# A change to a kernel

A Trainium2 kernel in Tile. Each change is traced through the code before it is run; then its result is given, and at the end why.

## The inputs

From the reference program:

~~~python
D_MODEL = 1024
BATCH = 1
SEQ = 2048
DEPTH = 1
CHUNK = 64
ATT_HEADS = 8
ATT_HEAD_DIM = 64
ATT_WIDTH = ATT_HEADS * ATT_HEAD_DIM
N_PREV_CHUNKS = 8
BAND_CHUNKS = N_PREV_CHUNKS + 1
REL_CLIP = 256
SSD_HEAD_DIM = 64
SSD_WIDTH = D_MODEL
SSD_HEADS = SSD_WIDTH // SSD_HEAD_DIM
SSD_GROUPS = 2
SSD_STATE = 128
SSD_CONV = 4
SSD_CHUNK = CHUNK
CONV_DIM = SSD_WIDTH + 2 * SSD_GROUPS * SSD_STATE
MIX_WIDTH = ATT_WIDTH + SSD_WIDTH
IN_PROJ = 3 * ATT_WIDTH + SSD_WIDTH + CONV_DIM + SSD_HEADS
SPLITS = [ATT_WIDTH, 2 * ATT_WIDTH, 3 * ATT_WIDTH,
          3 * ATT_WIDTH + SSD_WIDTH,
          3 * ATT_WIDTH + SSD_WIDTH + CONV_DIM]
D_FF = 4 * D_MODEL
EPS = 1e-5
kernel_name = "hymba_chunkattn_ssd_sqrelu_block"
_drawn_inputs = setup_inputs
def setup_inputs(seed: int = 0) -> dict:
    key = jax.random.key(seed)
    ks = jax.random.split(key, 16)
    f32 = jnp.float32
    x = jax.random.normal(ks[0], (BATCH, SEQ, D_MODEL), f32)
    norm_mix_w = 1.0 + 0.05 * jax.random.normal(ks[1], (DEPTH, D_MODEL), f32)
    w_in = jax.random.normal(ks[2], (DEPTH, D_MODEL, IN_PROJ), f32) * D_MODEL ** -0.5
    rel_bias = 0.1 * jax.random.normal(ks[3], (DEPTH, 2 * REL_CLIP + 1, ATT_HEADS), f32)
    conv_w = jax.random.normal(ks[4], (DEPTH, SSD_CONV, CONV_DIM), f32) * SSD_CONV ** -0.5
    conv_b = 0.01 * jax.random.normal(ks[5], (DEPTH, CONV_DIM), f32)
    dt0 = jnp.exp(jax.random.uniform(ks[6], (DEPTH, SSD_HEADS), f32,
                                     minval=np.log(1e-3), maxval=np.log(1e-1)))
    dt_bias = dt0 + jnp.log(-jnp.expm1(-dt0))
    a_log = jnp.log(jax.random.uniform(ks[7], (DEPTH, SSD_HEADS), f32, minval=1.0, maxval=16.0))
    d_skip = 1.0 + 0.1 * jax.random.normal(ks[8], (DEPTH, SSD_HEADS), f32)
    ssd_norm_w = 1.0 + 0.05 * jax.random.normal(ks[9], (DEPTH, SSD_WIDTH), f32)
    w_out = jax.random.normal(ks[10], (DEPTH, MIX_WIDTH, D_MODEL), f32) * MIX_WIDTH ** -0.5
    norm_mlp_w = 1.0 + 0.05 * jax.random.normal(ks[11], (DEPTH, D_MODEL), f32)
    w_ff1 = jax.random.normal(ks[12], (DEPTH, D_MODEL, D_FF), f32) * D_MODEL ** -0.5
    w_ff2 = jax.random.normal(ks[13], (DEPTH, D_FF, D_MODEL), f32) * D_FF ** -0.5
    norm_final_w = 1.0 + 0.05 * jax.random.normal(ks[14], (D_MODEL,), f32)
    return {"x": x, "norm_mix_w": norm_mix_w, "w_in": w_in, "rel_bias": rel_bias,
            "conv_w": conv_w, "conv_b": conv_b, "dt_bias": dt_bias, "a_log": a_log,
            "d_skip": d_skip, "ssd_norm_w": ssd_norm_w, "w_out": w_out,
            "norm_mlp_w": norm_mlp_w, "w_ff1": w_ff1, "w_ff2": w_ff2,
            "norm_final_w": norm_final_w}
def setup_inputs(seed=0):
    import zlib
    import numpy as np
    out = dict(_drawn_inputs(seed))
    spreads = {}
    factors = {'rel_bias': 8.0, 'conv_b': 5.615}
    for name, (base, spread) in spreads.items():
        noise = np.random.default_rng([zlib.crc32(name.encode()), seed]).standard_normal(out[name].shape)
        drawn = base * np.exp(spread * noise) if base else spread * noise
        out[name] = __import__('jax').numpy.asarray(drawn.astype(out[name].dtype))
    for name, factor in factors.items():
        out[name] = (out[name] * factor).astype(out[name].dtype)
    return out
~~~

## The kernel

This version passes the check below. Parts that the changes do not touch are left out, as marked.

~~~python
from contextlib import ExitStack
import concourse.bass as bass
import concourse.tile as tile
from concourse import mybir
from concourse.masks import make_identity
from concourse._compat import with_exitstack
F = mybir.dt.float32
R = mybir.dt.float32r
AF = mybir.ActivationFunctionType
ALU = mybir.AluOpType
PSUM = bass.MemoryType.PSUM
DRAM = bass.MemoryType.DRAM
TC = dict(schedule_with_timeline_sim=True)
P = 128
D = 1024
T = 2048
TH = 1024
NKT = D // P
HEADS = 8
FF = 4096
EPS = 1e-5
C_MIX, C_MLP, C_FIN, C_SSD, C_CW, C_CB, C_DS, C_AL, C_DTB = 0, 8, 16, 24, 32, 80, 92, 100, 116
NPAR = 120
FILL_0, FILL_1, FILL_A, FILL_Y = 3000, 4800, 880, 2100
FIRST = 2000
XB = 2
DT1, DT1B, DT2 = 32000, 10000, 5000
SSD0 = 13000
AHEAD, SKIP = 3, 2
HEAD = ((0, 512), (512, 1024))
W1, SQ = 7, 4
PA = {"P1": "A11", "P2": "A12", "P3": "S4", "P4": "A22", "P5": "S1", "P6": "S2", "P7": "S3"}
PB = {"P1": "B11", "P2": "B21", "P3": "B22", "P4": "T4", "P5": "T1", "P6": "T2", "P7": "T3"}
ON = {"P2": "P1", "P3": "P5", "P4": "P7"}
BLK = ("A21", "A22", "A11", "A12")
SUMS = {"B11": 0, "B22": 1, "T1": 2, "T3": 3, "B21": 4, "T2": 5, "T4": 6}
# ... lines 37 to 40 left out
FREED = (4, 5, 0, 2, 3, 1, 7, 6)
class Gemms:
    def __init__(self, load, split):
        self.load_, self.split_ = load, split
        self.units, self.at, self.gen = [], 0, None
        self.raw, self.w = {}, {}
        self.limit, self.due, self.held = None, 0, []
        self.horizon = 0
    def add(self, src, fn):
        self.units.append((src, fn))
    def load(self, i):
        if i < self.horizon and i not in self.raw and self.units[i][0] is not None:
            self.raw[i] = self.load_(self.units[i][0])
    def split(self, i):
        if i < self.horizon and i not in self.w and self.units[i][0] is not None:
            self.load(i)
            self.w[i] = self.split_(self.raw[i])
# ... lines 58 to 74 left out
    def fill(self, ns):
        self.due += ns
        while self.due > 0 and self.at < self.limit:
            self.due -= self.step() or 0
        self.due = min(self.due, 0)
    def finish(self, n):
        self.due = 0
        while self.at < n:
            self.step()
    def hold(self):
        while self.step() is not None:
            pass
        self.held.append(self.gen)
        self.gen = None
        self.at += 1
    def weave(self, n):
        for i in range(self.at, self.at + n):
            self.split(i)
        self.load(self.at + n)
        self.load(self.at + n + 1)
        gens = [self.units[i][1](*self.w.get(i, ())) for i in range(self.at, self.at + n)]
        yield
        left = list(gens)
        while left:
            left = [gen for gen in left if next(gen, None) is not None]
            yield
        for i in range(n):
            self.split(self.at + n + i)
        self.held += gens
        self.at += n
    def release(self, order=None):
        for i in order or range(len(self.held)):
            for _ in self.held[i]:
                pass
        self.held = []
@with_exitstack
def hymba(ctx, tc, xT, win, wdt, wout, w1, w2, par, rel, out):
    nc = tc.nc
    pe, act, dve, pool, sp = nc.tensor, nc.scalar, nc.vector, nc.gpsimd, nc.sync
    ctx.enter_context(tc.manual_schedule(engines={mybir.EngineType.PE}))
    def open_pool(name, side="left", space=None):
        es = ExitStack()
        kw = dict(name=name, bufs=1, reuse_waits="tile")
        if space is not None:
            kw["space"] = space
        else:
            kw["side"] = side
        return es, es.enter_context(tc.tile_pool(**kw))
    def bsl(b, n=512):
        return slice(b * n, (b + 1) * n)
    const = ctx.enter_context(tc.tile_pool(name="const", bufs=1, side="right"))
    wp = ctx.enter_context(tc.tile_pool(name="wp", bufs=1, side="right"))
    wq = ctx.enter_context(tc.tile_pool(name="wq", bufs=1, side="left"))
    dt_pool = ctx.enter_context(tc.tile_pool(name="dtp", bufs=1, side="right"))
    dram = ctx.enter_context(tc.tile_pool(name="dram", bufs=1, space=DRAM))
    def stream(src=None, shape=(P, TH), name="strm"):
        t = wp.tile(list(shape), F, name=name, tag="strm", bufs=2)
        if src is not None:
            sp.dma_start(t, src)
        return t
    ident = const.tile([P, P], F, name="ident")
    make_identity(nc, ident)
    ones = const.tile([P, P], F, name="ones")
    pool.memset(ones, 1.0)
    tri = const.tile([P, P], F, name="tri")
# ... lines 140 to 142 left out
    pr = const.tile([P, NPAR], F, name="pr")
    hcw = const.tile([P, 60], F, name="hcw")
    nmlp = const.tile([P, 8], F, name="nmlp")
    nega = const.tile([P, 16], F, name="nega")
    halo = const.tile([P, 12, 3], F, name="halo")
    pool.memset(halo, 0.0)
    state = [const.tile([P, 512], F, name=f"state{g}") for g in range(2)]
    def w_tile(name):
        return wq.tile([P, 8, P], R, name=name, tag="w", bufs=8)
    def parts(t):
        return t[:, 0], t[:, 1]
    h_d = dram.tile([2, NKT, P, TH], F, name="h_d")
    y_d = dram.tile([2, 8, P, TH], F, name="y_d")
    a_d = dram.tile([2, 4, P, TH], F, name="a_d")
    f_d = dram.tile([2, 4, 7, P, 4, 512], F, name="f_d")
    k_d = dram.tile([4, P, 2, 512], F, name="k_d")
    v_d = dram.tile([4, P, 4 * 256], F, name="v_d")
    cs_d = dram.tile([2, P, P], F, name="cs_d")
    def load_small():
        sp.dma_start(pr, par)
        act.activation(hcw, pr[:, C_CW:C_CW + 60], AF.Copy, scale=0.5)
        act.activation(nmlp, pr[:, C_MLP:C_MLP + 8], AF.Copy, scale=-1.0)
    def load_wd(s):
        wdtr = stream(wdt, (P, NKT, 16), "wdtr")
        wd = s.wd = dt_pool.tile([P, NKT, 48], R, name="wd")
        act.activation(wd[:, :, 0:16], wdtr, AF.Copy)
        act.activation(wd[:, :, 16:32], wdtr, AF.Copy, scale=0.0)
        dve.tensor_tensor(wd[:, :, 32:48], wdtr, wd[:, :, 0:16].bitcast(F), op=ALU.subtract)
    def split(hi, lo, raw):
        act.activation(hi, raw, AF.Copy)
        dve.tensor_tensor(lo, raw, hi.bitcast(F), op=ALU.subtract)
    def w_load(src):
        raw = wp.tile([P, 8, P], F, name="wraw", tag="wraw", bufs=2)
        sp.dma_start(raw, src)
        return raw
    def w_split(raw):
        hi, lo = w_tile("whi"), w_tile("wlo")
        split(hi, lo, raw)
        return hi, lo
    gm = Gemms(w_load, w_split)
    MM = 213
    def mm3(ps, terms, first=True, last=True, on=False):
        n = 3 * len(terms)
        i = 0
        for (wh, wl, xh, xl) in terms:
            for a, b in ((wh, xh), (wh, xl), (wl, xh)):
                pe.matmul(ps, a, b, start=(first and i == 0), stop=(last and i == n - 1),
                          skip_group_check=on)
                i += 1
            yield 3 * MM
    def rsqrt(v, r, t):
        act.activation(r, v, AF.Ln)
        act.activation(r, r, AF.Exp, scale=-0.5)
        act.activation(t, r, AF.Square)
        dve.tensor_tensor(t, t, v, op=ALU.mult)
        dve.tensor_scalar(t, t, -0.5, 1.5, op0=ALU.mult, op1=ALU.add)
        dve.tensor_tensor(r, r, t, op=ALU.mult)
    def split_scaled(src, w, hi, lo):
        act.activation(hi, src, AF.Copy, scale=w)
        dve.scalar_tensor_tensor(lo, src, w, hi.bitcast(F), op0=ALU.mult, op1=ALU.subtract)
    def split_loads(tile_, srcs):
        pairs = [parts(tile_()) for _ in srcs]
        for (_, lo), src in zip(pairs, srcs):
            sp.dma_start(lo.bitcast(F), src)
        def splits():
            for hi, lo in pairs:
                split(hi, lo, lo.bitcast(F))
                yield
        return pairs, splits()
    def x_tiles(s):
        return [s.xp.tile([P, 2, TH], R, name="x", tag="x", bufs=NKT) for _ in range(NKT)]
    def norm_rows(p_, ss, n, tp, q=None, scale=1.0 / D):
        sums = p_[:, 504:512] if p_.shape[1] == 512 else p_[:, 1016:1024]
        ss = ss if isinstance(ss, list) else [ss]
        for i, part in enumerate(ss):
            for t in range(n):
                pe.matmul(sums[:, t:t + 1], part[:, bsl(t, P)], ones[:, 0:1], start=(i == t == 0),
                          stop=(i == len(ss) - 1 and t == n - 1))
        v, r, t_, dg = tp(n)
        if q is None:
            dve.tensor_scalar(v, sums[:, 0:n], scale, EPS, op0=ALU.mult, op1=ALU.add)
        else:
            dve.tensor_tensor(v, sums[:, 0:n], q[0], op=ALU.mult)
            dve.tensor_scalar(v, v, scale, EPS, op0=ALU.mult, op1=ALU.add)
        act.activation(r, v, AF.Sqrt)
        dve.reciprocal(r, r)
        dve.tensor_tensor(t_, r, r, op=ALU.mult)
        dve.tensor_tensor(t_, t_, v, op=ALU.mult)
        dve.tensor_scalar(t_, t_, -0.5, 1.5, op0=ALU.mult, op1=ALU.add)
        if q is not None:
            dve.tensor_tensor(r, r, q[1], op=ALU.mult)
        dve.tensor_tensor(r, r, t_, op=ALU.mult)
        dve.tensor_tensor(dg, ident.unsqueeze(1).broadcast_to([P, n, P]),
                          r.unsqueeze(2).broadcast_to([P, n, P]), op=ALU.mult)
        yield
        dg = dg.rearrange("p a b -> p (a b)")
        for c in range(0, n * P, 512):
            w = min(512, n * P - c)
            pe.matmul(p_[:, c:c + w], ones, dg[:, c:c + w], start=True, stop=True)
        yield p_
    class H:
        pass
    hs = [H(), H()]
    def x_terms(s, wh, wl, c):
        return [(wh[:, kt, :], wl[:, kt, :], s.xh[kt][:, c], s.xl[kt][:, c]) for kt in range(NKT)]
    def cuts(s, ranges=((0, 512), (512, TH))):
        return [(c0 // 512, slice(c0 % 512, (c1 - 1) % 512 + 1), slice(c0, c1)) for c0, c1 in ranges]
    def in_proj(s, wh, wl, read, hold=None, ranges=((0, 512), (512, TH))):
        ps = {}
        wide = s.ps.tile([P, 2, 512], F, name="mw", tag="A", bufs=2) if hold == "A" else None
        for b, pc, c in cuts(s, ranges):
            if b not in ps:
                ps[b] = wide[:, b, :] if hold == "A" else s.ps.tile([P, 512], F, name="mm", tag="mm", bufs=2)
# ... lines 256 to 262 left out
    def u_dt(s):
        def fn():
            s.dtr = stream(None, (16, TH), "dtr")
            ps = {}
            for b, pc, c in cuts(s, s.head):
                if b not in ps:
                    ps[b] = s.ps.tile([P, 512], F, name="mm", tag="mm", bufs=2)
# ... lines 270 to 278 left out
    def u_conv(s, ci, keep):
        def fn(wh, wl):
            us = []
            def read(b, p_):
                if b == 0:
                    us.append(s.sa.tile([P, 1028], F, name="u", tag="u", bufs=2))
                    dve.tensor_copy(us[0][:, 0:3], halo[:, ci, :])
                act.activation(us[0][:, 3 + 512 * b:515 + 512 * b], p_, AF.Copy)
# ... lines 287 to 293 left out
            if ci < 8:
                o = s.sa.tile([P, TH], F, name="xs", tag="xs", bufs=8)
            else:
                o = s.sw.tile([P, TH], F, name="bc", tag="bc", bufs=4)
# ... lines 298 to 302 left out
            th = s.sa.tile([P, TH], F, name="th", tag="th", bufs=2)
# ... lines 304 to 307 left out
    def u_z(s, g, j):
        def fn(wh, wl):
            if g == 0:
                o = s.xs[0][j]
            elif j < 2:
                o = s.sw.tile([P, TH], F, name="sz", tag="bc", bufs=4)
            else:
                o = s.sa.tile([P, TH], F, name="sz", tag="xs", bufs=8)
            def read(b, p_):
                th = s.sw.tile([P, 512], F, name="zt", tag="yt", bufs=3)
                act.activation(th, p_, AF.Tanh, scale=0.5)
                y = o[:, bsl(b)]
                if g:
                    dve.scalar_tensor_tensor(y, th, 1.0, p_, op0=ALU.add, op1=ALU.mult)
                else:
                    dve.scalar_tensor_tensor(y, p_, 0.5, y, op0=ALU.mult, op1=ALU.mult)
                    dve.scalar_tensor_tensor(y, th, 1.0, y, op0=ALU.add, op1=ALU.mult)
# ... lines 325 to 329 left out
    def squares(s, g):
        xs = s.xs[g]
        s.yacc = s.sa.tile([P, 1028], F, name="yacc", tag="u", bufs=2)[:, :TH]
        act.activation(s.yacc, xs[0], AF.Square)
        for j in range(1, 4):
            sq = s.sa.tile([P, TH], F, name="ysq", tag="th", bufs=2)
            act.activation(sq, xs[j], AF.Square)
            dve.tensor_tensor(s.yacc, s.yacc, sq, op=ALU.add)
    def group_norm(s, g):
        xs = s.xs[g]
        r = s.sa.tile([P, 1028], F, name="yr", tag="u", bufs=2)[:, :TH]
        v = s.sw.tile([P, TH], F, name="rv", tag="rn", bufs=1)
        for b in range(2):
            p_ = s.ps.tile([P, 512], F, name="sB", tag="B", bufs=2)
            pe.matmul(p_, ones, s.yacc[:, bsl(b)], start=True, stop=True)
            dve.tensor_scalar(v[:, bsl(b)], p_, 1.0 / 512, EPS, op0=ALU.mult, op1=ALU.add)
        t = s.sa.tile([P, TH], F, name="rt", tag="th", bufs=2)
# ... lines 347 to 351 left out
    def u_group_norm(s, g):
        def fn():
            group_norm(s, g)
            yield 1800
        return fn
    def u_q(s, p):
        def fn(wh, wl):
            def read(b, p_):
                if b == 0:
                    s.qh[p] = [s.aw.tile([P, TH], R, name="qhh", tag="q", bufs=6) for _ in range(2)]
                    s.ql[p] = [s.aw.tile([P, TH], R, name="qll", tag="q", bufs=6) for _ in range(2)]
                for hd in range(2):
                    sl = slice(64 * hd, 64 * hd + 64)
                    hh, ll = s.qh[p][hd], s.ql[p][hd]
                    for o in range(2):
                        act.activation(hh[64 * o:64 * o + 64, bsl(b)], p_[sl, :], AF.Copy, scale=-0.125)
                    for o in range(2):
                        dve.scalar_tensor_tensor(ll[64 * o:64 * o + 64, bsl(b)], p_[sl, :], -0.125,
                                                 hh[sl, bsl(b)].bitcast(F), op0=ALU.mult, op1=ALU.subtract)
            yield from in_proj(s, wh, wl, read, "A" if p == 0 else None)
        return fn
    def u_k(s, p):
        def fn(wh, wl):
            def read(b, p_):
                if b == 0:
                    s.ks[p] = [s.kp.tile([P, 1536], R, name="ks", tag="ks", bufs=3) for _ in range(2)]
# ... lines 378 to 391 left out
    def u_v(s, p):
        def fn(wh, wl):
            vfs = []
            def read(b, p_):
                vf = s.al.tile([P, 512], F, name="vf", tag="vf", bufs=2)
                act.activation(vf, p_, AF.Copy)
                vfs.append(vf)
            yield from in_proj(s, wh, wl, read, "A" if p == 0 else None)
            vt = s.vt[p] = s.aw.tile([P, 12, 2, 2, 64], R, name="vt", tag="vt", bufs=2)
# ... lines 401 to 403 left out
            for b in range(2):
                vp = s.ps.tile([P, 512], F, name="sB", tag="B", bufs=2)
# ... lines 406 to 415 left out
    def u_wo_y(s, d):
        def fn(wh, wl):
            hx = stream(xT[d * P:(d + 1) * P, s.t0:s.t0 + TH])
            def terms(b, js):
                return [(wh[:, i, :], wl[:, i, :], s.ym[i][0][:, bsl(b)], s.ym[i][1][:, bsl(b)]) for i in js]
            ps = [s.ps.tile([P, 512], F, name="mm", tag="mm", bufs=2) for _ in range(2)]
# ... lines 422 to 434 left out
    def u_wo_a(s, dd):
        def fn(wh, wl):
            hs_, X = [], {n: (s.X[n][0][:, dd, :], s.X[n][1][:, dd, :]) for n in s.X}
            def tmp(name):
                return s.mp.tile([P, 512], F, name=name, tag="xt", bufs=5)
            def parts_of(n, src, w):
                split_scaled(src, w, *X[n])
            for z in range(2):
# ... lines 443 to 445 left out
                else:
                    hx = s.vp.tile([P, TH], F, name="hx", tag="h", bufs=2)
                    sp.dma_start(hx, h_d[s.hf, d])
                p_ = s.ps.tile([P, 2, 512], F, name="mf", tag="M", bufs=4)
# ... lines 450 to 479 left out
    def sum_a(n, o, v):
        a, b, op = {"S1": ("A21", "A22", ALU.add), "S2": ("S1", "A11", ALU.subtract),
                    "S3": ("A21", "A11", ALU.subtract), "S4": ("A12", "S2", ALU.subtract)}[n]
        o = {"S1": o, "S2": v.get("S1"), "S3": v.get("A21"), "S4": v.get("S2")}[n]
        dve.tensor_tensor(o, v[a], v[b], op=op)
        v[n] = o
    class Step1:
        def __init__(self, s, mp):
            self.s, self.mp, self.t, self.v = s, mp, {}, {}
        def load(self, i):
            raw = w_load(w1[self.mp, i]).rearrange("p (a b) c -> p a (b c)", a=2)
            self.v.update(zip((("A21", "A11"), ("A22", "A12"))[i], parts(raw)))
        def tile(self, n):
            self.t[n] = w_tile("w1").rearrange("p (a b) c -> p a (b c)", a=2)
        def split(self, n):
            if n[0] == "S":
                sum_a(n, self.s.vp.tile([P, 512], F, name="s1", tag="s1", bufs=1) if n == "S1" else None, self.v)
            if n not in self.t:
                self.tile(n)
            split(*parts(self.t[n]), self.v[n])
        def step(self, k):
            if k == 1:
                self.tile("S2")
            else:
                for n in {0: ("A11",), 2: ("S1", "S2"), 3: ("S3",), 4: ("A12",), 5: ("S4",), 6: ("A22",)}[k]:
                    self.split(n)
    def ff1(s, w, nw):
        for mp in range(16):
            nnw = Step1(s, mp + 2) if mp < 14 else None
            bank = {}
            def product(p, js):
                b = bank.get(ON.get(p, p))
                new = b is None
                if new:
                    b = bank[p] = s.ps.tile([P, 512], F, name="fb", tag="F", bufs=8)
                (wh, wl), (xh, xl) = parts(w.t[PA[p]]), s.X[PB[p]]
                for _ in mm3(b, [(wh[:, bsl(j, P)], wl[:, bsl(j, P)], xh[:, j, :], xl[:, j, :]) for j in js],
                             p not in ON and js[0] == 0, js[-1] == 3, p in ON):
                    pass
# ... lines 519 to 521 left out
            st = s.fw.tile([P, 8, 512], F, name="st", tag="st", bufs=2)
            a11, a22, t1, t3, a21, t2, t4, a12 = (st[:, i, :] for i in range(8))
            u = s.fw.tile([P, 512], F, name="u", tag="u", bufs=2)
            def square(o, x):
                act.activation(o, x, AF.Relu)
                act.activation(o, o, AF.Square)
# ... lines 528 to 558 left out
    def ff2(s):
        vs, ws, aa = [{} for _ in range(4)], {}, {}
        order = [(c, p) for c in range(4) for p in (ORD2F, ORD2, ORD2, ORD2L)[c]]
        def tile_w(c, n):
            i = (4 * c + BLK.index(n)) % 5
            vs[c][n] = s.f2.tile([P, 4, 512], F, name="w2", **(dict(tag="rb", bufs=2) if i < 2 else
                                                             dict(tag="ra", bufs=3)))
        def load_w(c, n, dps=slice(0, 4)):
            sp.dma_start(vs[c][n][:, dps, :], w2[c, BLK.index(n)][:, dps, :])
        def tile_s(c):
            vs[c]["S1"] = s.f2.tile([P, 4, 512], F, name="ws", tag="ws", bufs=1)
        def tile_wl(q):
            ws[q] = ([w_tile("w2h").rearrange("p (a b) c -> p a (b c)", a=2) for _ in range(2)],
                     s.f2.tile([P, 4, 512], R, name="wl", tag="wl", bufs=2))
# ... lines 573 to 586 left out
        def tile_a(q):
            aa[q] = [None, s.f2.tile([P, 4, 512], R, name="al", tag="al", bufs=3)]
        def load_a(q, js=slice(0, 4)):
            if q < len(order):
                c, p = order[q]
                if q:
                    tile_a(q)
                sp.dma_start(aa[q][1][:, js, :].bitcast(F), f_d[s.hf, c, SUMS[PB[p]]][:, js, :])
        def split_a(q):
            if q < len(order):
                if q:
                    aa[q][0] = s.f2.tile([P, 4, 512], R, name="ah", tag="ah", bufs=2)
                for js in (slice(0, 4),) if q else (slice(0, 2), slice(2, 4)):
                    hi, lo = (t[:, js, :] for t in aa[q])
                    split(hi, lo, lo.bitcast(F))
        def bank_of(c, p):
            if c == 0:
                return "N" if p == "P5" else "M"
            return "MN"[(c + ("P6", "P7" if c < 3 else "P1").count(p)) % 2]
        for n in ("A11", "A12", "A21", "A22"):
            tile_w(0, n)
        vs[0]["S1"] = s.f2.tile([P, 4, 512], F, name="ws", tag="ws", bufs=1)
        tile_a(0)
        aa[0][0] = s.f2.tile([P, 4, 512], R, name="ah", tag="ah", bufs=2)
# ... lines 611 to 620 left out
        load_w(0, "A22")
        bank = {}
        for q, (c, p) in enumerate(order):
            k = q % 7
# ... lines 625 to 628 left out
            if c < 3:
                for n in ({0: BLK[:1], 5: BLK[1:2], 6: BLK[2:]} if c == 0 else
                          {0: BLK[:1], 3: BLK[1:2], 5: BLK[2:]}).get(k, ()):
                    tile_w(c + 1, n)
                    load_w(c + 1, n)
            ah, al = aa[q]
            for g in range(2):
                if p not in ON:
                    bank[p, g] = s.ps.tile([P, 2, 512], F, name="mf", tag=bank_of(c, p), bufs=2)
                b = bank[ON.get(p, p), g]
                wh, wl = ws[q][0][g], ws[q][1][:, 2 * g:2 * g + 2, :]
                for js in (range(4),) if q else (range(2), range(2, 4)):
                    for z in range(2):
                        for _ in mm3(b[:, z, :], [(wh[:, z, bsl(j, P)], wl[:, z, bsl(j, P)], ah[:, j, :], al[:, j, :])
                                                  for j in js], p not in ON and js[0] == 0, js[-1] == 3, p in ON):
                            pass
                dps = slice(2 * g, 2 * g + 2)
                if p in ("P1", "P6"):
                    o = s.accu[:, dps, :]
                else:
                    m, n = {"P2": (0, 0), "P3": (0, 1), "P4": (1, 0), "P5": (1, 1), "P7": (1, 1)}[p]
                    o = s.acc[:, dps, m, n, :]
                if c == 0 and p not in ("P6", "P7"):
                    act.activation(o, b, AF.Copy)
                else:
                    dve.tensor_tensor(o, b, o, op=ALU.add)
                if c == 3 and p in ("P7", "P2", "P4"):
                    last_squares(s, g, m, n)
            if c == 3 and p == "P1":
                for m, n in ((1, 1), (0, 1), (1, 0)):
                    o = s.acc[:, :, m, n, :]
                    dve.tensor_tensor(o, o, s.accu, op=ALU.add)
                for g in range(2):
                    last_squares(s, g, 0, 1)
    def last_squares(s, g, m, n):
        if (n, m, g) not in s.osum:
            s.osum.append((n, m, g))
        first = len([x for x in s.osum if x[0] == n]) == 1
        o = s.acc[:, 2 * g:2 * g + 2, m, n, :]
        if first:
            act.activation(s.osq[n], o, AF.Square)
        else:
            sq = stream(None, (P, 2, 512), "osq")
            act.activation(sq, o, AF.Square)
            dve.tensor_tensor(s.osq[n], s.osq[n], sq, op=ALU.add)
    marks = {}
    def mark(hf, name):
        marks[hf, name] = len(gm.units)
    for hf in range(2):
        s = hs[hf]
        s.hf, s.t0 = hf, hf * TH
# ... lines 680 to 707 left out
    def until(s, name):
        gm.finish(marks[s.hf, name])
    def dt_chain(s):
        def sm(tag, name):
            return dt_pool.tile([P, P], F, name=name, tag=tag, bufs=1)
        dtp = s.ps.tile([P, 512], F, name="sB", tag="B", bufs=2)
        for c in range(8):
            pe.transpose(dtp[:, c * 16:(c + 1) * 16], s.dtr[:, c * P:(c + 1) * P], ident[:16, :16])
        u_ = sm("d0", "dt_u")
        dve.tensor_copy(u_, dtp[:, :P])
        e_ = sm("d1", "dt_e")
        act.activation(e_, u_, AF.Abs)
        act.activation(e_, e_, AF.Exp, scale=-1.0)
        s_ = sm("d2", "dt_s")
        dve.tensor_scalar(s_, e_, 2.0, None, op0=ALU.add)
        dve.reciprocal(s_, s_)
        dve.tensor_tensor(s_, s_, e_, op=ALU.mult)
        s2 = sm("d3", "dt_s2")
        dve.tensor_tensor(s2, s_, s_, op=ALU.mult)
        dve.tensor_scalar(e_, s2, 2.0 / 17.0, 2.0 / 15.0, op0=ALU.mult, op1=ALU.add)
        for n in (13, 11, 9, 7, 5, 3, 1):
            dve.tensor_tensor(e_, e_, s2, op=ALU.mult)
            dve.tensor_scalar(e_, e_, 2.0 / n, None, op0=ALU.add)
        dve.tensor_tensor(e_, e_, s_, op=ALU.mult)
        s.dtt = sm("d4", "dtt")
        dve.scalar_tensor_tensor(s.dtt, u_, 0.0, e_, op0=ALU.max, op1=ALU.add)
        if s.hf == 0:
            tc.keep_in_program_order(act.activation(nega, pr[:, C_AL:C_AL + 16], AF.Exp))
            act.activation(nega, nega, AF.Copy, scale=-1.0)
        da = sm("d3", "at")
        dve.tensor_tensor(da.rearrange("p (c h) -> p c h", h=16), s.dtt.rearrange("p (c h) -> p c h", h=16),
                          nega.unsqueeze(1).broadcast_to([P, 8, 16]), op=ALU.mult)
        yield
        csp = s.ps.tile([P, 512], F, name="sB", tag="B", bufs=2)
        pe.matmul(csp[:, 0:P], tri, da, start=True, stop=True)
        pe.matmul(csp[:, P:2 * P], ones, da, start=True, stop=True)
        s.cst = sm("d0", "cst")
        dve.tensor_copy(s.cst, csp[:, 0:P])
        s.etot = sm("d1", "etot")
        act.activation(s.etot, csp[:, P:2 * P], AF.Exp)
        s.dec = sm("d2", "dec")
        dve.tensor_tensor(s.dec, csp[:, P:2 * P], s.cst, op=ALU.subtract)
        act.activation(s.dec, s.dec, AF.Exp)
        yield
        csT = s.ps.tile([P, 512], F, name="sB", tag="B", bufs=2)
        pe.transpose(csT[:, 0:P], s.cst, ident)
        csr = sm("d3", "csr")
        dve.tensor_copy(csr, csT[:, 0:P])
        sp.dma_start(cs_d[s.hf], csr)
        yield
    def ssd_a(s, g, c):
        r = H()
        sw, hf = s.sw, s.hf
# ... lines 761 to 763 left out
        E = r.E = sw.tile([P, 8, P], F, name="csb", tag="csb", bufs=3)
        sp.dma_start(E, cs_d[hf, col, :].partition_broadcast(P))
        r.ecs = sw.tile([P, 4, P], F, name="ecs", tag="ecs", bufs=2)
        src = cs_d[hf, col, :].rearrange("(j two) l -> two j l", two=2)
# ... lines 768 to 773 left out
        tp = s.ps.tile([P, 512], F, name="sB", tag="B", bufs=2)
        for j in range(4):
            pe.transpose(tp[:, bsl(j, P)], xs[j][:, ch], ident)
        r.X = sw.tile([P, 8, 64], F, name="X", tag="X", bufs=2)
        dve.tensor_tensor(r.X, tp.rearrange("p (h d) -> p h d", d=64),
                          s.dtt[:, col].unsqueeze(2).broadcast_to([P, 8, 64]), op=ALU.mult)
        sB = s.ps.tile([P, 512], F, name="sB", tag="B", bufs=2)
        pe.transpose(sB[:, 0:P], Bf[:, ch], ident)
        pe.matmul(sB[:, P:2 * P], Bf[:, ch], Cf[:, ch], start=True, stop=True)
        cbm = sw.tile([P, P], F, name="cbm", tag="cbm", bufs=2)
        dve.tensor_tensor(cbm, sB[:, P:2 * P], tri, op=ALU.mult)
        r.Bt = sw.tile([P, P], F, name="Bt", tag="Bt", bufs=2)
# ... lines 786 to 788 left out
        r.Xd = sw.tile([P, 8, 64], F, name="Xd", tag="Xd", bufs=2)
        dve.tensor_tensor(r.Xd, r.X, s.dec[:, col].unsqueeze(2).broadcast_to([P, 8, 64]), op=ALU.mult)
        return r
    def ssd_b(s, g, c, r):
# ... lines 793 to 796 left out
        yp = s.ps.tile([P, 2, 512], F, name="yp", tag="A", bufs=2)
        yd = yp[:, 0, :].rearrange("p (j l) -> p j l", l=P)
        yo = yp[:, 1, :].rearrange("p (j l) -> p j l", l=P)
        t = s.sw.tile([P, 4, P], F, name="yt", tag="yt", bufs=3)
# ... lines 801 to 811 left out
        if not last:
            st = s.ps.tile([P, 512], F, name="sB", tag="B", bufs=2)
# ... lines 814 to 824 left out
    def ssd(s, g, fill):
        gm.fill(SSD0)
        r = ssd_a(s, g, 0)
        gm.fill(fill)
        for c in range(8):
            n = ssd_a(s, g, c + 1) if c < 7 else None
            gm.fill(fill)
            ssd_b(s, g, c, r)
            gm.fill(fill)
            r = n
    def att_s(s, p, hd, qg, i):
        if qg == 0 and i == 0:
            head = 2 * p + hd
            s.bias = s.al.tile([P, 640], F, name="bias", tag="bias", bufs=2)
# ... lines 839 to 846 left out
        S = s.ps.tile([P, 2, 512], F, name="S", tag="A", bufs=2)
# ... lines 848 to 851 left out
        pt = s.al.tile([P, 640], F, name="pt", tag="pt", bufs=2)
        mx = s.al.tile([P, 1], F, name="mx", tag="mx", bufs=4)
        sm = s.al.tile([P, 1], F, name="sum", tag="sum", bufs=4)
# ... lines 855 to 864 left out
    def att_t(s, i, r):
        pt, nk = r
        if i == 0:
            s.ph = s.kp.tile([P, 4, 5, P], R, name="ph", tag="ph", bufs=1)
            s.pl = s.kp.tile([P, 4, 5, P], R, name="pl", tag="pl", bufs=1)
        n = nk * P
        tp = s.ps.tile([P, 2, 512], F, name="tp", tag="A", bufs=2).rearrange("p a b -> p (a b)")
# ... lines 872 to 877 left out
    def att_v(s, p, hd, qg):
        pv = s.ps.tile([P, 512], F, name="sB", tag="B", bufs=2)
        order = [kb for kb in (4, 3, 5, 2, 6, 1, 7, 0) if kb >= (4 if s.hf == 0 and qg == 0 else 0)]
        z = 0
        for kb in order:
            i0, i1 = max(0, kb - 4), min(3, kb)
            lhsT = s.vt[p][:, 4 * qg + kb, hd, :, :].rearrange("p a d -> p (a d)")
            b0 = i0 * 4 + kb
            for t_ in (s.ph, s.pl):
                rhs = t_.rearrange("p i c k -> p (i c) k")[:, b0:b0 + 4 * (i1 - i0) + 1:4, :]
                pe.matmul(pv[:, i0 * P:(i1 + 1) * P], lhsT, rhs, start=(z == 0), stop=(z == 2 * len(order) - 1))
                z += 1
        vs = s.al.tile([64, 512], F, name="vs", tag="vf", bufs=2)
        act.activation(vs, pv[64:128, :], AF.Copy)
        dve.tensor_tensor(vs, pv[0:64, :], vs, op=ALU.add)
        sp.dma_start(a_d[s.hf, p, 64 * hd:64 * hd + 64, bsl(qg)], vs)
    def open_y(s):
        gm.limit = marks[s.hf, "woy"]
        s.ytiles = x_tiles(s)
        s.ym, s.ysplit = split_loads(lambda: s.ytiles.pop(0), [y_d[s.hf, i] for i in range(8)])
        for _ in range(AHEAD):
            next(s.ysplit)
    def attention(s):
# ... lines 901 to 903 left out
        def fill(ns):
            if s.skip:
                s.skip -= 1
                return
            gm.fill(ns)
            if gm.at >= marks[s.hf, "p3"] and s.ym is None:
                open_y(s)
                s.skip = SKIP
        s.ym, s.skip = None, 0
        for n, b in enumerate(blocks):
            nr = None
            if n + 1 < len(blocks):
                if blocks[n + 1][0] != b[0]:
                    until(s, f"p{b[0] + 1}")
# ... lines 918 to 930 left out
    def last_rows(s, n, p_):
        def tp(n):
            t = [s.fw.tile([P, n], F, name="tn", tag="tn", bufs=6) for _ in range(3)]
            return *t, s.fw.tile([P, n, P], F, name="dg", tag="dg", bufs=2)
        rows = norm_rows(p_, [s.osq[n][:, z, :] for z in range(2)], 4, tp,
                         (s.rc[:, 0, 4 * n:4 * n + 4], s.rc[:, 1, 4 * n:4 * n + 4]))
        yield next(rows)
        r = next(rows)[:, 0:512]
        for d in range(NKT):
            o = s.acc[:, d // 2, d % 2, n, :]
            dve.scalar_tensor_tensor(o, o, pr[:, C_FIN + d:C_FIN + d + 1], r, op0=ALU.mult, op1=ALU.mult)
            sp.dma_start(out[d * P:(d + 1) * P, s.t0 + 512 * n:s.t0 + 512 * n + 512], o)
            yield
    def mixer(s):
        s.es_s1, s.sa = open_pool(f"ssda{s.hf}", "left")
        s.es_s2, s.sw = open_pool(f"ssdb{s.hf}", "right")
        gm.limit = marks[s.hf, "m0"]
        gm.release()
        if s.hf == 0:
            gm.fill(DT1)
        else:
            gm.fill(DT1B)
        for _ in s.chain:
            gm.fill(DT2)
        until(s, "m0")
        gm.limit = marks[s.hf, "m1"]
        ssd(s, 0, FILL_0)
        until(s, "m1")
        gm.limit = marks[s.hf, "z"]
        ssd(s, 1, FILL_1)
        until(s, "z")
        for j in range(4):
            o = s.xs[1][j]
            dve.scalar_tensor_tensor(o, s.sz[4 + j], 0.5, o, op0=ALU.mult, op1=ALU.mult)
        squares(s, 1)
        gm.hold()
        group_norm(s, 1)
        gm.hold()
        gm.hold()
        s.es_s2.close()
        s.es_s1.close()
        s.es_a2, s.kp = open_pool(f"attb{s.hf}", "left")
        s.es_a1, s.al = open_pool(f"atta{s.hf}", "right")
        s.es_a3, s.aw = open_pool(f"attc{s.hf}", "right")
        gm.limit = marks[s.hf, "p3"]
        gm.release((1, 2, 0))
        gm.fill(FIRST)
        attention(s)
        s.es_a3.close()
        s.es_a1.close()
        s.es_a2.close()
        s.es_v, s.vp = open_pool(f"vp{s.hf}", "right")
        s.es_m, s.mp = open_pool(f"am{s.hf}", "right")
        s.am, asplit = split_loads(lambda: s.mp.tile([P, 2, TH], R, name="am", tag="am", bufs=4),
                                   [a_d[s.hf, i] for i in range(4)])
        for _ in asplit:
            pass
        until(s, "woy")
        s.es_ps.close()
        s.es_x.close()
    def means(p_, v):
        for b in range(2):
            dve.tensor_scalar(v[:, bsl(b)], p_[b], 1.0 / D, EPS, op0=ALU.mult, op1=ALU.add)
    def sums_f(s, src):
        p_ = [s.ps.tile([P, 512], F, name="fb", tag="F", bufs=8) for _ in range(2)]
        for b in range(2):
            pe.matmul(p_[b], ones, src[:, bsl(b)], start=True, stop=True)
        return p_
    def mlp(s):
        s.es_ps, s.ps = open_pool(f"psW{s.hf}", space=PSUM)
        s.es_xx, xx = open_pool(f"xx{s.hf}", "left")
        s.X = {}
        for p in ORD1:
            n = PB[p]
            s.X[n] = tuple(xx.tile([P, 4, 512], R, name=f"x{n}{i}") for i in "hl")
# ... lines 1006 to 1018 left out
        s.es_ps, s.ps = open_pool(f"psF{s.hf}", space=PSUM)
        s.es_f, s.fw = open_pool(f"ff{s.hf}", "right")
        ra = s.fw.tile([P, TH], F, name="ra")
        n = hs[1]
        def squares_of(src, kt):
            hx = stream(src)
            act.activation(hx if kt else ra, hx, AF.Square)
            if kt:
                dve.tensor_tensor(ra, ra, hx, op=ALU.add)
        for mp in ff1(s, w, nw):
# ... lines 1029 to 1031 left out
            elif mp == 6:
                s.v = s.vp.tile([P, TH], F, name="v", tag="h", bufs=2)
# ... lines 1034 to 1036 left out
            elif mp == 7:
                p_ = s.ps.tile([P, 512], F, name="fb", tag="F", bufs=8)
                for t in range(8):
                    pe.matmul(p_[:, t:t + 1], ra[:, bsl(t, P)], ident[:, 0:1], start=True, stop=True)
                s.rc = const.tile([P, 2, 8], F, name="rc")
                dve.tensor_copy(s.rc[:, 1, :], p_[:, 0:8])
                dve.tensor_tensor(s.rc[:, 0, :], s.rc[:, 1, :], s.rc[:, 1, :], op=ALU.mult)
            elif s.hf == 0 and 8 <= mp < 12:
                for kt in (2 * mp - 16, 2 * mp - 15):
                    squares_of(xT[kt * P:(kt + 1) * P, TH:2 * TH], kt)
            elif s.hf == 0 and mp == 13:
                s.rx = s.vp.tile([P, TH], F, name="rx", tag="h", bufs=2)
                rv = stream(None, name="rv")
                means(sums_f(s, ra), rv)
                rsqrt(rv, s.rx, ra)
            elif mp == 15:
                s.es_xx.close()
                s.es_g, s.f2 = open_pool(f"f2{s.hf}", "left")
                products = ff2(s)
                next(products)
        s.es_f.close()
        s.es_ps.close()
        s.es_ps, s.ps = open_pool(f"psG{s.hf}", space=PSUM)
        s.es_f, s.fw = open_pool(f"fg{s.hf}", "right")
        s.acc = s.fw.tile([P, 4, 2, 2, 512], F, name="acc")
        s.accu = s.fw.tile([P, 4, 512], F, name="accu")
        s.osq = [s.accu[:, 2 * n:2 * n + 2, :] for n in range(2)]
        s.osum = []
        tail = lambda: s.ps.tile([P, 2, 512], F, name="mf", tag="M", bufs=2).rearrange("p a b -> p (a b)")
        for c, k, p in products:
            if s.hf == 0 and (c, k) == (2, 2):
                load_wd(n)
            if s.hf == 0 and (c, k) == (3, 6):
                gm.horizon = len(gm.units)
                gm.split(gm.at + 1)
            if c == 1 or (c, k) == (2, 0):
                d = 7 * (c - 1) + k
                hx = stream(h_d[s.hf, d])
                dve.tensor_tensor(hx, hx, s.v, op=ALU.mult)
                o = s.acc[:, d // 2, d % 2].rearrange("p a b -> p (a b)")
                dve.tensor_tensor(o, o, hx, op=ALU.add)
        if s.hf == 0:
            s.es_g.close()
            s.es_ps.close()
            n.es_x, n.xp = open_pool("xp1", "left")
            n.es_ps, n.ps = open_pool("psA1", space=PSUM)
            xt = x_tiles(n)
            n.xh, n.xl = zip(*(parts(xt[i]) for i in FREED))
            for kt in range(NKT):
                src = xT[kt * P:(kt + 1) * P, TH:2 * TH]
                xr = w_load(src.rearrange("p (a b) -> p a b", b=P)).rearrange("p a b -> p (a b)") if kt % 2 else stream(src)
                dve.tensor_tensor(xr, xr, s.rx, op=ALU.mult)
                split_scaled(xr, pr[:, C_MIX + kt:C_MIX + kt + 1], n.xh[kt], n.xl[kt])
            rows = [last_rows(s, b, n.ps.tile([P, 512], F, name="sB", tag="B", bufs=2)) for b in (1, 0)]
            products = gm.weave(3)
            for _ in range(NKT + 1):
                next(products)
            for r in rows:
                next(r)
            for _ in products:
                pass
            for r in rows:
                for _ in r:
                    pass
            n.chain = dt_chain(n)
            next(n.chain)
            s.es_f.close()
            s.es_v.close()
        else:
            for b in (1, 0):
                for _ in last_rows(s, b, tail()):
                    pass
            s.es_f.close()
            s.es_v.close()
            s.es_g.close()
            s.es_ps.close()
    s = hs[0]
    gm.horizon = marks[0, "woa"]
    s.es_x, s.xp = open_pool("xp0", "left")
    s.xh, s.xl = zip(*(parts(t) for t in x_tiles(s)))
    s.es_ps, s.ps = open_pool("psA0", space=PSUM)
    es_n, nw = open_pool("norm0", "right")
    xr = [nw.tile([P, TH], F, name=f"xr{kt}") for kt in range(NKT)]
    warm = nw.tile([P, 1], F, name="warm")
    act.activation(warm, ones[:, 0:1], AF.Sqrt)
    def x_load(c):
        for kt in range(NKT):
            sp.dma_start(xr[kt][:, c], xT[kt * P:(kt + 1) * P, c])
    def x_squares(c):
        w = c.stop - c.start
        ss = nw.tile([P, 512], F, name="ss", tag="ss", bufs=2)[:, :w]
        for kt in range(NKT):
            sq = nw.tile([P, 512], F, name="sq", tag="sq", bufs=SQ)[:, :w] if kt else ss
            act.activation(sq, xr[kt][:, c], AF.Square)
            if kt:
                add = dve.tensor_tensor(ss, ss, sq, op=ALU.add)
                if c.start:
                    tc.keep_in_program_order(add)
                yield ss
    def x_norm(c, ss, following, found):
        w = c.stop - c.start
        def tp(n):
            t = [nw.tile([P, n], F, name="tn", tag="tn", bufs=6) for _ in range(3)]
            return *t, nw.tile([P, n, P], F, name="dg", tag="dg", bufs=1)
        rows = norm_rows(s.ps.tile([P, 512], F, name="sB", tag="B", bufs=2), ss, w // P, tp)
        yield next(rows)
        r = next(rows)[:, :w]
        for kt in range(NKT):
            xb = nw.tile([P, 512], F, name="xb", tag="xb", bufs=XB)[:, :w]
# ... lines 1146 to 1167 left out
        for _ in range(W1 if i + 1 < len(cols) else NKT):
            next(products)
    for _ in products:
        pass
    es_n.close()
    s.chain = dt_chain(s)
# ... lines 1174 to 1177 left out
def _layout(inp):
# ... lines 1179 to 1210 left out
    a["rel"] = c(np.tile(rel[idx].T, (1, 129)))
    return a
_INS = ["xT", "win", "wdt", "wout", "w1", "w2", "par", "rel"]
def kernel(**inputs):
# ... lines 1215 to 1220 left out
    for n in _INS:
        arrays[f"in_{n}"] = a[n]
        args.append(nc.dram_tensor(f"in_{n}", a[n].shape, mybir.dt.from_np(a[n].dtype), kind="ExternalInput").ap())
    args.append(nc.dram_tensor("out_0", (D, T), F, kind="ExternalOutput").ap())
# ... lines 1225 to 1229 left out
~~~

## The check

Each version is built for the chip and then run in the instruction-level simulator with its race detector on. The run must end, and the outputs must be finite and agree with the reference within bounds. A version can fail by a data race, a semaphore race, a deadlock, NaN or inf, wrong values, a read of memory that it has not written, or a refusal by the build. The simulator fills memory that was never written with NaN and refuses most reads of bytes that still belong to an earlier tile. Tile gives a tile its slot at its first write; tiles of one tag take their slots in the order in which the code first writes them, while other ready work may be reordered; a deadlock over slots is found when the kernel is built.

## Change 1, to the kernel above

~~~diff
--- before.py
+++ after.py
@@ -154,6 +154,7 @@
     h_d = dram.tile([2, NKT, P, TH], F, name="h_d")
     y_d = dram.tile([2, 8, P, TH], F, name="y_d")
     a_d = dram.tile([2, 4, P, TH], F, name="a_d")
+    x_d = dram.tile([NKT, P, TH], F, name="x_d")
     f_d = dram.tile([2, 4, 7, P, 4, 512], F, name="f_d")
     k_d = dram.tile([4, P, 2, 512], F, name="k_d")
     v_d = dram.tile([4, P, 4 * 256], F, name="v_d")
@@ -632,16 +633,39 @@
                     tile_w(c + 1, n)
                     load_w(c + 1, n)
             ah, al = aa[q]
-            for g in range(2):
-                if p not in ON:
-                    bank[p, g] = s.ps.tile([P, 2, 512], F, name="mf", tag=bank_of(c, p), bufs=2)
+            def product(g, js, c=slice(0, 512)):
+                if p not in ON and (p, g) not in bank:
+                    bank[p, g] = s.ps.tile([P, 2, 512], F, name="mf", tag=bank_of(*order[q]), bufs=2)
                 b = bank[ON.get(p, p), g]
                 wh, wl = ws[q][0][g], ws[q][1][:, 2 * g:2 * g + 2, :]
+                for z in range(2):
+                    for _ in mm3(b[:, z, c], [(wh[:, z, bsl(j, P)], wl[:, z, bsl(j, P)], ah[:, j, c], al[:, j, c])
+                                              for j in js], p not in ON and js[0] == 0, js[-1] == 3, p in ON):
+                        pass
+                return b
+            if q == len(order) - 1:
+                if s.hf == 0:
+                    banks = [product(g, range(4)) for g in range(2)]
+                    yield 3, 7, p
+                    for g in range(2):
+                        o = s.acc[:, 2 * g:2 * g + 2, 1, 0, :]
+                        dve.tensor_tensor(o, banks[g], o, op=ALU.add)
+                        last_squares(s, g, 1, 0)
+                else:
+                    s.sq = [stream(None, (P, 2, 512), "osq") for _ in range(2)]
+                    for h in range(2):
+                        cs = bsl(h, 256)
+                        for g in range(2):
+                            b = product(g, range(4), cs)
+                            for z in range(2):
+                                o = s.acc[:, 2 * g + z, 1, 0, cs]
+                                dve.tensor_tensor(o, b[:, z, cs], o, op=ALU.add)
+                                act.activation(s.sq[g][:, z, cs], o, AF.Square)
+                            yield 3, 7 + h, g
+                return
+            for g in range(2):
                 for js in (range(4),) if q else (range(2), range(2, 4)):
-                    for z in range(2):
-                        for _ in mm3(b[:, z, :], [(wh[:, z, bsl(j, P)], wl[:, z, bsl(j, P)], ah[:, j, :], al[:, j, :])
-                                                  for j in js], p not in ON and js[0] == 0, js[-1] == 3, p in ON):
-                            pass
+                    b = product(g, js)
                 dps = slice(2 * g, 2 * g + 2)
                 if p in ("P1", "P6"):
                     o = s.accu[:, dps, :]
@@ -652,7 +676,7 @@
                     act.activation(o, b, AF.Copy)
                 else:
                     dve.tensor_tensor(o, b, o, op=ALU.add)
-                if c == 3 and p in ("P7", "P2", "P4"):
+                if c == 3 and p in ("P7", "P2"):
                     last_squares(s, g, m, n)
             if c == 3 and p == "P1":
                 for m, n in ((1, 1), (0, 1), (1, 0)):
@@ -928,18 +952,26 @@
             r = nr
         gm.fill(2000)
         att_v(s, *group)
-    def last_rows(s, n, p_):
+    def last_rows(s, n, p_, h=None):
+        nt, t0 = (4, 0) if h is None else (2, 2 * h)
+        cs = slice(t0 * P, (t0 + nt) * P)
         def tp(n):
-            t = [s.fw.tile([P, n], F, name="tn", tag="tn", bufs=6) for _ in range(3)]
-            return *t, s.fw.tile([P, n, P], F, name="dg", tag="dg", bufs=2)
-        rows = norm_rows(p_, [s.osq[n][:, z, :] for z in range(2)], 4, tp,
-                         (s.rc[:, 0, 4 * n:4 * n + 4], s.rc[:, 1, 4 * n:4 * n + 4]))
+            t = [s.fw.tile([P, 4], F, name="tn", tag="tn", bufs=6)[:, :n] for _ in range(3)]
+            return *t, s.fw.tile([P, 4, P], F, name="dg", tag="dg", bufs=2)[:, :n]
+        squares = [s.osq[n][:, z, cs] for z in range(2)]
+        if h is not None:
+            squares += [t[:, z, cs] for t in s.sq for z in range(2)]
+        rows = norm_rows(p_, squares, nt, tp,
+                         tuple(s.rc[:, i, 4 * n + t0:4 * n + t0 + nt] for i in range(2)))
         yield next(rows)
-        r = next(rows)[:, 0:512]
+        r = next(rows)[:, 0:nt * P]
+        yield
         for d in range(NKT):
-            o = s.acc[:, d // 2, d % 2, n, :]
-            dve.scalar_tensor_tensor(o, o, pr[:, C_FIN + d:C_FIN + d + 1], r, op0=ALU.mult, op1=ALU.mult)
-            sp.dma_start(out[d * P:(d + 1) * P, s.t0 + 512 * n:s.t0 + 512 * n + 512], o)
+            o = s.acc[:, d // 2, d % 2, n, cs]
+            op = dve.scalar_tensor_tensor(o, o, pr[:, C_FIN + d:C_FIN + d + 1], r, op0=ALU.mult, op1=ALU.mult)
+            if s.hf == 0:
+                tc.keep_in_program_order(op)
+            sp.dma_start(out[d * P:(d + 1) * P, s.t0 + 512 * n + cs.start:s.t0 + 512 * n + cs.stop], o)
             yield
     def mixer(s):
         s.es_s1, s.sa = open_pool(f"ssda{s.hf}", "left")
@@ -1063,12 +1095,41 @@
         s.osq = [s.accu[:, 2 * n:2 * n + 2, :] for n in range(2)]
         s.osum = []
         tail = lambda: s.ps.tile([P, 2, 512], F, name="mf", tag="M", bufs=2).rearrange("p a b -> p (a b)")
+        rows = []
         for c, k, p in products:
+            if s.hf == 0 and c == 0 and k > 2:
+                for kt in (2 * k - 6, 2 * k - 5):
+                    hx = stream(xT[kt * P:(kt + 1) * P, TH:2 * TH])
+                    dve.scalar_tensor_tensor(hx, hx, pr[:, C_MIX + kt:C_MIX + kt + 1], s.rx,
+                                             op0=ALU.mult, op1=ALU.mult)
+                    sp.dma_start(x_d[kt], hx)
             if s.hf == 0 and (c, k) == (2, 2):
                 load_wd(n)
+            if s.hf == 0 and (c, k) == (3, 4):
+                gm.horizon = len(gm.units)
+                gm.load(gm.at + 1)
+                gm.load(gm.at + 2)
             if s.hf == 0 and (c, k) == (3, 6):
-                gm.horizon = len(gm.units)
                 gm.split(gm.at + 1)
+                gm.split(gm.at + 2)
+            if s.hf == 0 and k == 7:
+                s.es_g.close()
+                n.es_x, n.xp = open_pool("xp1", "left")
+                xt = x_tiles(n)
+                n.xh, n.xl = zip(*(parts(xt[i]) for i in FREED))
+                for hi, lo, src in zip(n.xh, n.xl, (x_d[kt] for kt in range(NKT))):
+                    sp.dma_start(lo.bitcast(F), src)
+                for hi, lo in zip(n.xh, n.xl):
+                    split(hi, lo, lo.bitcast(F))
+            if s.hf == 1 and (c, k) == (3, 6):
+                rows.append(last_rows(s, 1, tail()))
+                next(rows[0])
+            if s.hf == 1 and (c, k, p) == (3, 7, 0):
+                for _ in rows[0]:
+                    pass
+            if s.hf == 1 and (c, k, p) == (3, 8, 0):
+                rows.append(last_rows(s, 0, tail(), 0))
+                next(rows[1])
             if c == 1 or (c, k) == (2, 0):
                 d = 7 * (c - 1) + k
                 hx = stream(h_d[s.hf, d])
@@ -1076,17 +1137,8 @@
                 o = s.acc[:, d // 2, d % 2].rearrange("p a b -> p (a b)")
                 dve.tensor_tensor(o, o, hx, op=ALU.add)
         if s.hf == 0:
-            s.es_g.close()
             s.es_ps.close()
-            n.es_x, n.xp = open_pool("xp1", "left")
             n.es_ps, n.ps = open_pool("psA1", space=PSUM)
-            xt = x_tiles(n)
-            n.xh, n.xl = zip(*(parts(xt[i]) for i in FREED))
-            for kt in range(NKT):
-                src = xT[kt * P:(kt + 1) * P, TH:2 * TH]
-                xr = w_load(src.rearrange("p (a b) -> p a b", b=P)).rearrange("p a b -> p (a b)") if kt % 2 else stream(src)
-                dve.tensor_tensor(xr, xr, s.rx, op=ALU.mult)
-                split_scaled(xr, pr[:, C_MIX + kt:C_MIX + kt + 1], n.xh[kt], n.xl[kt])
             rows = [last_rows(s, b, n.ps.tile([P, 512], F, name="sB", tag="B", bufs=2)) for b in (1, 0)]
             products = gm.weave(3)
             for _ in range(NKT + 1):
@@ -1096,15 +1148,20 @@
             for _ in products:
                 pass
             for r in rows:
+                next(r)
+            n.chain = dt_chain(n)
+            next(n.chain)
+            for r in rows:
                 for _ in r:
                     pass
-            n.chain = dt_chain(n)
-            next(n.chain)
             s.es_f.close()
             s.es_v.close()
         else:
-            for b in (1, 0):
-                for _ in last_rows(s, b, tail()):
+            rows.append(last_rows(s, 0, tail(), 1))
+            for r in rows[1:]:
+                next(r)
+            for r in rows[1:]:
+                for _ in r:
                     pass
             s.es_f.close()
             s.es_v.close()
~~~

### Trace

1. The diff, hunk by hunk.
 - `x_d`: a new DRAM tile [8, 128, 1024].
 - `ff2`: `product(g, js, c=...)` replaces the inline matmuls. The PSUM tile `mf` (tag M or N, bufs=2, 2 banks each) is now created under `p not in ON and (p, g) not in bank`. The last product gets its own branch, with yields of k = 7 or 8 and with `s.sq` (tag strm) for half 1.
 - `last_squares` is no longer called from the common path for P4.
 - `last_rows`: an optional half `h`, an additional bare yield, and `tn`/`dg` tiles of fixed width that are sliced.
 - `mlp` loop: stores to `x_d`, `gm.load` at (3, 4), two splits at (3, 6), the opening of `xp1` at k == 7, and rows for half 1 started during the loop.
 - The tail of `mlp`: the old x loads are removed, and `dt_chain` moves before the rows' output loops.

2. `x_d` writes. For c = 0 and k = 3, 4, 5, 6, the pair `(2*k-6, 2*k-5)` gives 0,1, then 2,3, then 4,5, then 6,7. All eight slices are written before `sp.dma_start(lo.bitcast(F), src)` reads them at k == 7. `s.rx` is written at mp == 13, before these products. Tile tracks the DRAM tile's write and read, and the DMA's completion gates the read. Closed.

3. The last product. Its literal target is `s.acc[:, 2*g:2*g+2, 1, 0, :]`, which is the (1, 0) entry of P4. The order lists are not printed. P4 is in `ON`, so `b = bank["P7", g]`, `start` is false and the 256-column halves accumulate onto P7's columns. For half 1, h = 0 covers columns 0 to 255 and h = 1 covers 256 to 511. No start flag clears the bank between them, and each column gets its 12 terms once per z. Closed on arithmetic.

4. Which tile does `bank[p, g]` name? The old code assigned a new tile every time a product outside `ON` came up. The new code creates one only if the key is absent. `bank = {}` stands once, before `for q, (c, p) in enumerate(order)`, and the key holds no c. In the printed lines nothing removes a key. Four lines of the loop head are left out. They are unchanged by the diff, and the old code had no need to clear the dictionary.

5. Running that by hand. The products outside `ON` are P1, P5, P6 and P7.
 - c = 0: each makes tiles for g = 0 and 1. `bank_of(0, p)` gives N for P5 and M for P1, P6 and P7. So tag M gets six tiles over two slots, and tag N gets two over two.
 - At q = 0 the two `js` halves call `product` twice per g. The second call finds the key, so the guard does there what it was put in for.
 - c = 1 (q = 7 to 13): (P1, 0), (P1, 1), (P6, 0) and the rest are all present. No tile is made, and `b` is the tile object of c = 0. The matmuls write that old tile again with `start=True`.
 - c = 2 and c = 3 do the same. The last access to each tile therefore lies in chunk 3.

6. Do the slots survive this? A tile's release depends on all its accessors. In c = 0 the first M pair, whichever product it belongs to, takes both M slots. The second M product's tile needs one of them at its first matmul, so it waits for the first pair's release. That release now waits for matmuls and for reads (`dve.tensor_tensor(o, b, o, op=ALU.add)`) in c = 1, 2 and 3. PE is under `manual_schedule`, so its matmuls keep the order of the code, and the second M product of c = 0 stands before every matmul of c = 1. The second product waits for the release, the release waits for later matmuls, and those matmuls stand behind the second product on PE. This is a cycle over slots.

7. Could another slot break it? Tag M has bufs=2, each tile spanning two banks, so M takes four banks and N the other four. PSUM has eight banks of 2 KiB per partition, as the Trainium skill states, so nothing is spare. The N pair does not help, since tag M has its own slots. The pool's `reuse_waits="tile"` changes neither the slot count nor the accessors. The cycle holds for half 0 already, in the first chunk of `ff2`.

8. If a hidden line did empty `bank` once per chunk, the cycle would vanish. Nothing printed suggests it, and emptying it per product would break the `ON` lookups.

9. The remaining places.
 - Closing `es_g` at k == 7: the generator resumes with only the `banks` adds into `acc` and the squares. The wl, ah and al reads were issued before the yield. Closed.
 - `rows[0]` at (3, 6), half 1: `osq[1]` is part of `accu`, and it needs all n = 1 squares. Whether the yield comes before or after the products of that k is in left-out lines, but the last product is P4 (n = 0), so n = 1 can already be complete.
 - `s.sq` takes both strm slots. The `hx` streams end at (2, 0), so the slots come free.
 - In `last_rows` with h set, six parts feed `norm_rows`: two of `osq[0]` and four of `s.sq`. `osq[0]` then holds the other n = 0 squares, and `s.sq` holds only those of (1, 0), so none is counted twice.
 - For n = 2 columns, `rc` is sliced `4*n+t0 : 4*n+t0+2`, which matches `sums[:, 0:2]`. The `tn` and `dg` slices are SBUF and legal for VectorE.
 - `gm.load` at (3, 4) fills two `wraw` slots, and the splits at (3, 6) read both. Closed.

10. Weighing. One fault stands: the persistent `bank` keys make the tiles of chunk 0 live through chunk 3 while tag M must turn over within chunk 0. It does not depend on the schedule, because PE's order is fixed, and it is met while slots are assigned at build time, before any value is computed. The forecast is a deadlock over slots. The remaining doubt is a hidden line that empties `bank`, or a builder that reports the reused tile as a stale access instead.

Verdict before the run: it deadlocks (chance of passing: 9 in 100).

### Result

The version deadlocked.

~~~text
DeadlockException: Deadlock detected!
Tile wraw_10250 (needed by I-10251, InstDMACopy from kernel.py::177) is waiting for a slot of tag 'wraw' (without tag= or offset=, a tile's tag is its name) of pool 'wp' (bufs=2); all of that tag's slots are held by wraw_10008, wraw_10010.
Tile w2_8688 (needed by I-8689, InstDMACopy from kernel.py::568) is waiting for a slot of tag 'rb' of pool 'f20' (bufs=2); all of that tag's slots are held by w2_8294, w2_8295.
Tile strm_8954 (needed by I-8955, InstDMACopy from kernel.py::133) is waiting for a slot of tag 'strm' (without tag= or offset=, a tile's tag is its name) of pool 'wp' (bufs=2); all of that tag's slots are held by strm_8818, strm_8887.
Tile w2_9037 (needed by I-9038, InstDMACopy from kernel.py::568) is waiting for a slot of tag 'ra' of pool 'f20' (bufs=3); all of that tag's slots are held by w2_8342, w2_8766, w2_8835.
Tile mf_8545 (needed by I-8546, InstMatmult from kernel.py::190) is waiting for a slot of tag 'M' of pool 'psG0' (bufs=2); all of that tag's slots are held by mf_8344, mf_8370.
Tile al_8613 (needed by I-8614, InstDMACopy from kernel.py::595) is waiting for a slot of tag 'al' (without tag= or offset=, a tile's tag is its name) of pool 'f20' (bufs=3); all of that tag's slots are held by al_8404, al_8467, al_8540.
Tile wl_8607 (needed by I-8610, InstTensorTensor from kernel.py::174) is waiting for a slot of tag 'wl' (without tag= or offset=, a tile's tag is its name) of pool 'f20' (bufs=2); all of that tag's slots are held by wl_8461, wl_8534.
Tile ah_8615 (needed by I-8616, InstActivation from kernel.py::173) is waiting for a slot of tag 'ah' (without tag= or offset=, a tile's tag is its name) of pool 'f20' (bufs=2); all of that tag's slots are held by ah_8469, ah_8542.
If the tiles on a line above must be live at the same time, raise bufs= for their tag or give some of them another tag.
  line 1282, in kernel: with tile.TileContext(nc, **TC) as tc:
~~~

## Trying a fix

Steps 4 to 6 found this fault. mf_8545 is the third tile of tag 'M', and mf_8344 and mf_8370 are the first pair, kept by lookups in later chunks. The lines for wraw, strm, rb, ra, al, wl and ah follow from it. Each product must start with fresh keys.

~~~diff
--- before.py
+++ after.py
@@ -634,4 +634,6 @@
                     load_w(c + 1, n)
             ah, al = aa[q]
+            for g in range(2):
+                bank.pop((p, g), None)
             def product(g, js, c=slice(0, 512)):
                 if p not in ON and (p, g) not in bank:
~~~

Every product outside ON now takes new PSUM tiles in each chunk, while both js parts of q = 0 share one, and P2, P3 and P4 still find their partners. Tag counts return to the earlier ones. The risk is in the tail of half 0: both rows hold the two B slots while dt_chain takes a third B tile, and the row outputs pinned to program order stand behind it on VectorE. That could be a second deadlock. Chance of passing: 50 in 100.

The patched version deadlocked.

~~~text
DeadlockException: Deadlock detected!
Tile strm_15065 (needed by I-15066, InstDMACopy from kernel.py::133) is waiting for a slot of tag 'strm' (without tag= or offset=, a tile's tag is its name) of pool 'wp' (bufs=2); all of that tag's slots are held by dtr_10278, strm_14954.
Tile sB_10475 (needed by I-10476, InstMatmult from kernel.py::741) is waiting for a slot of tag 'B' of pool 'psA1' (bufs=2); all of that tag's slots are held by sB_10272, sB_10273.
Tile wraw_10851 (needed by I-10852, InstDMACopy from kernel.py::177) is waiting for a slot of tag 'wraw' (without tag= or offset=, a tile's tag is its name) of pool 'wp' (bufs=2); all of that tag's slots are held by wraw_10715, wraw_10783.
[cut]
~~~

### A second try, on top of the first

The run shows the first fault gone and a second that it hid. sB_10475 waits in tag 'B' of pool 'psA1' at line 741, which, counted with the added lines, is dt_chain's first pe.transpose. Its slots are likely held by the two row tiles, sB_10272 and sB_10273. last_rows reads them in its output operations, which half 0 now issues after next(n.chain), each pinned by tc.keep_in_program_order(op). Those stand on VectorE behind tensor_copy(u_, dtp), which needs the transposes, which need a row tile's release. dtr_10278 feeds those transposes, so it keeps a strm slot; the wraw line likely follows, and the text is cut. The row factors must leave PSUM before the chain. s.osq[n] is dead after the sums, so it can hold them without new space, and both the order and the pin stay.

~~~diff
--- before.py
+++ after.py
@@ -968,4 +968,7 @@
         yield next(rows)
         r = next(rows)[:, 0:nt * P]
+        if s.hf == 0:
+            dve.tensor_copy(s.osq[n][:, 0, :], r)
+            r = s.osq[n][:, 0, :]
         yield
         for d in range(NKT):
~~~

The copy is now the last access to each row tile and stands before the chain in the code, so a B slot frees without any pinned output. The sums have read s.osq[n] by then, the two rows use separate halves of accu, and the fp32 copy leaves the values unchanged. Half 1 keeps reading PSUM, since its column halves share osq[0]. What remains is a further fault behind the cut message, or one in the half 1 tail, which no run has reached. Chance of passing: 77 in 100.

The patched version passed the check.

The pass bears out both cures, each shown by the message that went away. Both row tiles now end at a copy ahead of `dt_chain`, while the chain's early place and `tc.keep_in_program_order(op)` stay. The patch gives up no part of the change and adds two VectorE copies in half 0. The second cause guessed at the slots' owners, with "likely", and the run supports that guess. The patched version was not run on a chip.

## Why change 1 failed

The rule for both cycles comes from Tile's slot handling: a slot comes free only after every access to its tile, and an access that an engine's fixed order puts behind the waiting instruction closes a cycle when no other slot of the tag can come free. Before the change, `if p not in ON:` made new tiles in every chunk, and half 0 ran both rows' output loops before `dt_chain` took its first tile of tag `B`.

On a chip. The build stops while the instructions are being ordered, so no program exists and nothing reaches a chip.

The trace in hindsight. Steps 5 and 6 decided the first result: the keys outlive their chunk, and PE's fixed order closes the cycle. Step 10's "One fault stands" says more than the trace had checked. Step 9 passed over tag `B`, where in half 0 both rows hold the two slots while `next(n.chain)` needs one and the pinned outputs come after it. The second run showed that this was a fault too.

Step 9 is right that "The `hx` streams end at (2, 0)", but that alone does not free the slots for `s.sq`: in half 1 `last_squares` takes `strm` slots later. Those tiles end at their add into `s.osq[n]`, so they come free too.

Steps 4 and 5 leaned on left-out lines at the loop head, and the order lists are not printed. The runs settle step 8's doubt, since fresh keys removed the first deadlock, and step 10's, since the builder reported slots and no stale access.

To carry over. When a tile's creation moves behind a "not already in the dictionary" test inside a loop, check that the key changes or is removed wherever the old code made a new tile. When work that takes a tile moves ahead of the last reads of the tiles that hold its tag's slots, check that those reads are not pinned behind that work.
